# A change to a kernel

A Trainium2 kernel in raw Bass. Each change is traced through the code before it is run; then its result is given, and at the end why.

## The inputs

From the reference program:

~~~python
D_MODEL = 1024
BATCH = 1
SEQ = 256
DEPTH = 2
DEC_BATCH = 1
DEC_SEQ = 32
PAST_LEN = 256
CHUNK = 64
N_AB_LAYERS = (DEPTH + 1) // 2
N_RET_LAYERS = DEPTH // 2
EPS = 1e-6
GLA_HEADS = 4
GLA_DK = 64
GLA_DV = 128
GLA_QK = GLA_HEADS * GLA_DK
A_WIDTH = GLA_HEADS * GLA_DV
GLA_GATE_RANK = 16
GLA_TAU = 16.0
A_COLS = 2 * GLA_QK + A_WIDTH + GLA_GATE_RANK + A_WIDTH
A_SPLITS = [GLA_QK, 2 * GLA_QK, 2 * GLA_QK + A_WIDTH, 2 * GLA_QK + A_WIDTH + GLA_GATE_RANK]
RWKV_HEADS = 8
RWKV_N = 64
B_WIDTH = RWKV_HEADS * RWKV_N
RWKV_DECAY_LORA = 64
RWKV_A_LORA = 64
RWKV_GATE_LORA = 128
RWKV_GN_EPS = 64e-5
B_COLS = 3 * B_WIDTH + RWKV_DECAY_LORA + RWKV_A_LORA + RWKV_GATE_LORA
B_SPLITS = [B_WIDTH, 2 * B_WIDTH, 3 * B_WIDTH, 3 * B_WIDTH + RWKV_DECAY_LORA,
            3 * B_WIDTH + RWKV_DECAY_LORA + RWKV_A_LORA]
RET_HEADS = 4
RET_DK = D_MODEL // RET_HEADS
RET_DV = 2 * D_MODEL // RET_HEADS
RET_QK = RET_HEADS * RET_DK
RET_V = RET_HEADS * RET_DV
D_FF = 2816
~~~

The reference program's inputs, by name, type and shape:

~~~text
x_prompt: float32 [1, 256, 1024]
x_sample: float32 [1, 32, 1024]
state_gla: float32 [1, 1, 4, 64, 128]
state_rwkv: float32 [1, 1, 8, 64, 64]
state_shift: float32 [1, 1, 1, 1792]
state_ret: float32 [1, 1, 4, 256, 512]
norm_mix: float32 [2, 1024]
norm_ffn: float32 [2, 1024]
norm_final: float32 [1024]
ab_w_in: float32 [1, 1024, 3344]
ab_w_out: float32 [1, 1024, 1024]
gla_w_gate2: float32 [1, 16, 256]
gla_b_gate: float32 [1, 256]
gla_norm: float32 [1, 128]
rwkv_mu: float32 [1, 1792]
rwkv_w0: float32 [1, 512]
rwkv_w2: float32 [1, 64, 512]
rwkv_a0: float32 [1, 512]
rwkv_a2: float32 [1, 64, 512]
rwkv_g2: float32 [1, 128, 512]
rwkv_k_k: float32 [1, 512]
rwkv_k_a: float32 [1, 512]
rwkv_r_k: float32 [1, 8, 64]
rwkv_gn_g: float32 [1, 512]
rwkv_gn_b: float32 [1, 512]
ret_w_in: float32 [1, 1024, 6144]
ret_gn_g: float32 [1, 2048]
ret_gn_b: float32 [1, 2048]
ret_w_out: float32 [1, 2048, 1024]
ffn_w1: float32 [1, 1024, 2816]
ffn_w3: float32 [1, 1024, 2816]
ffn_w2: float32 [1, 2816, 1024]
moe_router: float32 [1, 1024, 8]
moe_w1: float32 [1, 8, 1024, 2816]
moe_w3: float32 [1, 8, 1024, 2816]
moe_w2: float32 [1, 8, 2816, 1024]
~~~

## The kernel

This version passes the check below. Parts that the changes do not touch are left out, as marked.

~~~python
from contextlib import ExitStack
import numpy as np
import concourse.bass as bass
from concourse import mybir
from concourse.alu_op_type import AluOpType as ALU
ACT = mybir.ActivationFunctionType
F32 = mybir.dt.float32
I32 = mybir.dt.int32
AX_X = mybir.AxisListType.X
P = 128
D, KD = 1024, 8
TP, TS = 256, 32
T = TP + TS
C = 32
NCH = T // C
GROUPS = [(0, 128), (128, 128), (256, 32)]
DFF = 2816
KF = DFF // P
NEXP = 8
QA, KA, VA, GA, OGA = 0, 256, 512, 1024, 1040
B0 = 1552
RB, KB, VB, LORA = B0, B0 + 512, B0 + 1024, B0 + 1536
RING = 3
RINGX = 11
CAP = 112
EPS = 1e-6
SMALL_LOADS = 8
def const_layout():
    at, n = {}, 0
    for name, w in (("ident", 128), ("ones", 128), ("heads", 128), ("incl_t", 256), ("strict_incl_t", 256),
                    ("strict", 128), ("scan", T), ("chunk", 4), ("ident64", 64), ("cos", T), ("sin", T),
                    ("ret_mask", 4 * 256), ("ret_k", 3 * 4), ("ret_q", 4 * 32), ("cols", 128), ("before", 128)):
        at[name] = (n, w)
        n += w
    return at, n
def const_array():
    at, n = const_layout()
    c = np.zeros((P, n), np.float32)
    def put(name, a):
        o, w = at[name]
        c[:, o:o + w] = np.asarray(a, np.float64).reshape(P, w).astype(np.float32)
# ... lines 42 to 51 left out
    put("scan", np.tile((np.arange(T) % C != 0)[None], (P, 1)))
# ... lines 53 to 66 left out
    put("ret_q", np.tile((gam[:, None] ** (np.arange(32)[None] + 1)).reshape(1, -1), (P, 1)))
    put("cols", np.tile(np.arange(P)[None], (P, 1)))
    put("before", i[:, None] < i[None, :])
    return c
ROWS = [("norm_mix", 16), ("norm_ffn", 16), ("norm_final", 8), ("gla_b_gate", 2), ("gla_norm", 1), ("rwkv_mu", 14),
        ("rwkv_w0", 4), ("rwkv_a0", 4), ("rwkv_k_k", 4), ("rwkv_k_a", 4), ("rwkv_r_k", 4), ("rwkv_gn_g", 4),
        ("rwkv_gn_b", 4), ("state_shift", 14), ("ret_gn_g", 16), ("ret_gn_b", 16)]
VEC = {}
# ... lines 75 to 80 left out
NVEC = _n
class Tally:
    def __init__(self, sem, name=""):
        self.sem, self.name, self.base, self.k, self.i, self.per = sem, name, 0, 0, None, 0
    def enter(self, i, per):
        self.base, self.k, self.i, self.per = self.base + self.k, 0, i, per
    def leave(self, n):
        assert self.k in (0, self.per), (self.name, self.k, self.per)
        self.base, self.k, self.i = self.base + self.per * n, 0, None
    def value(self, d=0):
        v = self.base + self.k + d
        return v if self.i is None else self.i * self.per + v
    def low(self, d=0):
        return self.base + self.k + d
    def made(self, ins, n=1):
        ins.then_inc(self.sem, n)
        self.k += n
        return ins
    def wait(self, eng, d=0):
        eng.wait_ge(self.sem, self.value(d))
    def next(self, eng, n=1):
        self.k += n
        eng.wait_ge(self.sem, self.value())
    def link(self, eng, ins):
        self.made(ins)
        eng.wait_ge(self.sem, self.value())
SEMAPHORES = """
# ... lines 108 to 112 left out
    rw_ghs rw_mn rw_z rw_yi rw_mns rw_state rw_step rw_zs rw_ys rw_final rw_y rw_mean rw_ysq rw_var rw_read
    shifts_turned mixed abo_added ffn_silu ffn_made ffn_added ret_done ret_evac ret_vturned ret_rotated
    ret_kturned ret_scores ret_vtok ret_ktok ret_att ret_state_in ret_o ret_states ret_stated_p ret_stated_s
    ret_osb ret_mean ret_osq ret_var reto_added logits frames_turned picked placed frames_tok x_give x_taken
    x_h x_gave x_read x_y x_added x_out x_ready y_turned roots eps_set lora_raw lora_shifted act_chain gate_log
    gate_sums gate_exps decay_sums decay_exps gla_og gla_root rw_kroot rw_yis rw_out rw_centred rw_root
    shifts_out ret_buffer ret_centred ret_root logits_centred logits_exp x_silu y_copied y_stored dve_chain
    round_end stored
"""
GLA_PER = dict(unit_used=6, gla_evac=6, gla_feats=1, gla_scores=1, gla_turned=3, gla_vt=3, gla_kx=3, gla_updates=3,
               gla_masked=1, gla_states=1, gla_o=1, gla_osq=1, gla_osum=1, gla_read=1, gla_og=1, gla_root=1, dve_chain=12)
RW_PER = dict(unit_used=3, rw_evac=3, rw_ksq=1, rw_ksum=1, rw_state_in=1, rw_state_turned=1, rw_feats=1, rw_turned=3,
# ... lines 125 to 128 left out
FFN_PER = dict(unit_used=6, first_block=6, ffn_made=6, ffn_silu=6)
DOWN_PER = dict(unit_used=3)
RET_PER = dict(unit_used=6, first_block=6, ret_done=1, ret_evac=12, ret_vturned=1, ret_rotated=1, ret_kturned=1, ret_scores=1,
               ret_vtok=1, ret_ktok=1, ret_att=1, ret_state_in=16, ret_o=1, ret_states=1, ret_stated_p=1, ret_stated_s=1, ret_osb=1, ret_mean=1,
               ret_osq=1, ret_var=1, ret_centred=1, ret_root=1, ret_buffer=1, dve_chain=5)
X_PER = dict(x_give=1, x_taken=1, x_h=1, x_gave=1, x_read=11, slot_free=33, x_y=1, x_added=8, x_out=8, x_silu=11)
def program(nc, a, o):
    with ExitStack() as ctx:
        layer0 = ExitStack()
        def sb(name, shape, where=ctx, dt=F32):
            return where.enter_context(nc.sbuf_tensor(name, shape, dt))
        ps = ctx.enter_context(nc.psum_tensor("ps", [P, 8, 512], F32))
        sem = {}
        for name in SEMAPHORES.split():
            sem[name] = ctx.enter_context(nc.semaphore(name))
        x_arrived = [ctx.enter_context(nc.semaphore(f"expert_weights_arrived_{s}")) for s in range(RINGX)]
        arrived = [ctx.enter_context(nc.semaphore(f"weights_arrived_{s}")) for s in range(RING)]
# ... lines 146 to 150 left out
        xT = sb("xT", [P, KD, T])
# ... lines 152 to 155 left out
        def K(name, lo=0, n=None):
            at, w = const_layout()[0][name]
            return const[:, at + lo:at + (w if n is None else lo + n)]
        def V(name, j=0, n=1):
            return vec[:, VEC[name][0] + j:VEC[name][0] + j + n]
        epsb = sb("epsb", [P, 8])
        def eps(e):
            return epsb[:, (EPS, 64e-5, None, 1e-5).index(e):][:, 0:1]
        def one():
            return epsb[:, 2:3]
        def chunks(ap):
            return ap.rearrange("p (c t) -> p c t", t=C)
# ... lines 168 to 170 left out
        L = layer0
# ... lines 172 to 185 left out
        G = ExitStack()
# ... lines 187 to 220 left out
        F = ExitStack()
# ... lines 222 to 224 left out
        R = ExitStack()
# ... lines 226 to 240 left out
        X = ExitStack()
        xring = sb("xring", [P, RINGX, KD * 256], X)
        htok = sb("htok", [P, 3, D], X)
        top = sb("top", [P, 3, 8], X)
        topi = sb("topi", [P, 3, 8], X, mybir.dt.uint32)
        topf = sb("topf", [P, 3, 8], X)
        prob = sb("prob", [P, 3, NEXP], X)
        pick = sb("pick", [P, 3, NEXP], X)
        gate = sb("gate", [P, 3, NEXP], X)
        place = sb("place", [P, 3, NEXP], X)
        small = sb("small", [P, 16], X)
        counts = sb("counts", [P, NEXP], X)
        rounds = sb("rounds", [1, 1], X, I32)
        take_f = sb("take_f", [P, 3, CAP], X)
        give_f = sb("give_f", [P, 3, CAP], X)
        giveT = sb("giveT", [CAP, T], X)
        hx = sb("hx", [P, KD, CAP], X)
        gx_ = sb("gx_", [P, KF, CAP], X)
        xsil = sb("xsil", [P, 2, 2 * CAP], X)
        yx = sb("yx", [CAP, D], X)
        X.close()
        ytok = htok
        W_IN = a["ab_w_in"][0].rearrange("(k p) n -> p k n", p=P)
        W_OUT = a["ab_w_out"][0].rearrange("(k p) n -> p k n", p=P)
        W1, W3, W2, W_RET, W_RETO = (a[n][0].rearrange("(k p) n -> p k n", p=P) for n in ("ffn_w1", "ffn_w3", "ffn_w2", "ret_w_in", "ret_w_out"))
        X1, X3, X2 = (a[n][0].rearrange("e (k p) n -> e p k n", p=P) for n in ("moe_w1", "moe_w3", "moe_w2"))
        def norm_columns(r):
            return [V("norm_mix", 0, 8), V("norm_ffn", 0, 8), V("norm_mix", 8, 8), V("norm_ffn", 8, 8), V("norm_final", 0, 8)][r]
        def count_rounds(eng):
            return eng.value_load(rounds[0:1, 0:1], min_val=1, max_val=-(-T // CAP))
        block = ctx.enter_context(nc.Block())
        @block.sync
        def _(sp):
            used = Tally(sem["unit_used"], "unit_used")
            unit = [0, None, 0]
            def load(parts):
                sent, i, per = unit
                if sent >= RING or i is not None:
                    need = max(sent - RING + 1, 1)
                    sp.wait_ge(sem["unit_used"], need if i is None else i * per + need)
                slot = sent % RING
                for n, (dst, src) in enumerate(parts):
                    sp.dma_start(dst(slot), src).then_inc(arrived[slot], 16)
                unit[0] += 1
            def columns(w, c0, n, k0=0):
                return [(lambda s: ring[:, s, 0:KD * n].rearrange("p (k n) -> p k n", k=KD), w[:, k0:k0 + KD, bass.ds(c0, n)])]
# ... lines 287 to 310 left out
            def down(k, half):
                return [(lambda s: ring[:, s, 0:1024].rearrange("p (k n) -> p k n", k=2), W2[:, k, 512 * half:512 * half + 512])]
# ... lines 313 to 327 left out
            for j in range(4):
                for kh in range(2):
                    load(columns(W_RETO, 256 * j, 256, KD * kh))
            sp.wait_ge(sem["slot_free"], RINGX)
            sp.wait_ge(sem["ret_stored"], 32 * 4)
            sp.wait_ge(sem["rounds_known"], 1)
            with sp.Fori(0, count_rounds(sp)) as r:
                with sp.Fori(0, NEXP) as e:
                    turn = r * NEXP + e
                    for k in range(33):
                        sp.wait_ge(sem["slot_free"], turn * 33 + (k + 1))
                        if k < 22:
                            w = X3 if k % 2 else X1
# ... lines 341 to 347 left out
        def _(pe):
            t = {n: Tally(s, n) for n, s in sem.items()}
            unit = [0, None, 0]
            def take():
                k, i, per = unit
                v = 16 * (k // RING + 1)
                pe.wait_ge(arrived[k % RING], v if i is None else i * (16 * per // RING) + v)
                unit[0] += 1
                return k % RING
            def gemm(out, slot, c0, width, rhs, start=True, stop=True, ks=KD, m=P):
                w = ring[:, slot, 0:ks * width].rearrange("p (k n) -> p k n", k=ks)
                for k in range(ks):
                    ins = nc.tensor.matmul(out, w[:, k, c0:c0 + m], rhs[:, k, :], start=start and k == 0, stop=stop and k == ks - 1)
                return ins
            def enter(i, per, units):
                for n, p in per.items():
                    t[n].enter(i, p)
                unit[1:] = [i, units]
            def leave(n, per):
                for name in per:
                    t[name].leave(n)
                unit[0] += (n - 1) * unit[2]
                unit[1:] = [None, 0]
            def norm():
                t["squares"].next(pe)
                for k in range(KD):
                    ins = nc.tensor.matmul(ps[:, 7, 0:T], K("ones"), yT[:, k, :], start=k == 0, stop=k == KD - 1)
                t["square_sums"].made(ins)
                t["normed"].next(pe)
            pe.wait_ge(sem["in_const"], 16)
            pe.wait_ge(sem["in_rows"], 16 * len(ROWS))
            nc.tensor.transpose(ps[:, 0, 0:99], rows[0:99, 0, :], K("ident")[0:99, 0:99])
# ... lines 380 to 385 left out
                    ins = nc.tensor.transpose(ps[:, 2 + k % 4, g0:g0 + n], xrow[0:n, g, k * P:(k + 1) * P], K("ident")[0:n, 0:n])
# ... lines 387 to 409 left out
            t["lora_out"].k = 4
            t["lora_out"].wait(pe)
            with pe.Fori(0, 2) as i:
                enter(i, GLA_PER, 6)
                for b in range(6):
                    if b >= 2:
                        t["gla_evac"].wait(pe, b - 1)
                    s = take()
                    t["unit_used"].made(gemm(ps[:, b % 2, 0:T], s, 0, 128, hT))
# ... lines 419 to 428 left out
                        ins = nc.tensor.transpose(ps[0:n, 4 + g, j * P:(j + 1) * P], src, K("ident"))
# ... lines 430 to 452 left out
                nc.tensor.matmul(ps[:, 3, 0:T], K("ones"), go[:, 0, :], start=True, stop=True)
# ... lines 454 to 471 left out
                        ins = nc.tensor.transpose(ps[0:n, 5 + g, j * P:(j + 1) * P], src[:, g0:g0 + n], K("ident"))
# ... lines 473 to 492 left out
                def square(level, g, n, both):
                    for h in range(2):
                        if level == 0:
                            plain, turned = rpw[0:n, 0, g, h, 0, 0:n], rsc[0:n, g, h, 0, 0:n]
                        else:
                            plain, turned = (rpw[0:n, level % 2, g, h, x, 0:n] for x in range(2))
                        ins = nc.tensor.matmul(ps[0:n, 2 + g, 256 * h:256 * h + n], turned, plain, start=True, stop=True)
                        if both:
                            ins = nc.tensor.matmul(ps[0:n, 2 + g, 256 * h + 128:256 * h + 128 + n], plain, turned, start=True, stop=True)
                    t["rw_squared"].made(ins)
# ... lines 503 to 561 left out
                    ins = nc.tensor.transpose(ps[:, 2 + s2, 0:P], rst[:, slot, :], K("ident"))
# ... lines 563 to 582 left out
            def ffn_up(first):
                for b in range(4):
                    if not first:
                        t["ffn_silu" if b < 2 else "ffn_made"].next(pe)
                    if b % 2 == 0:
                        s = take()
                    t["unit_used" if b % 2 else "first_block"].made(gemm(ps[:, b, 0:T], s, 128 * (b % 2), 256, hT))
# ... lines 590 to 596 left out
            def ffn_down(k, half, first, last):
                s = take()
                w = ring[:, s, 0:1024].rearrange("p (k n) -> p k n", k=2)
                for x in range(2):
                    for n in range(4):
                        ins = nc.tensor.matmul(ps[:, 4 - 4 * half + n, 0:T], w[:, x, n * P:(n + 1) * P], gT[:, k + x, :],
                                               start=first and x == 0, stop=last and x == 1)
                t["unit_used"].made(ins)
                return ins
# ... lines 606 to 616 left out
            with pe.Fori(0, 4) as i:
                enter(i, RET_PER, 6)
                for b in range(12):
                    if b == 0:
                        t["ret_done"].wait(pe, 1)
                    if b >= 4:
                        t["ret_evac"].wait(pe, b - 3)
                    if b % 2 == 0:
                        s = take()
# ... lines 626 to 629 left out
                        ins = nc.tensor.transpose(ps[0:n, 4 + g, j * P:(j + 1) * P], rvf[:, j, g0:g0 + n], K("ident"))
# ... lines 631 to 634 left out
                        ins = nc.tensor.transpose(ps[0:n, g // 2, (2 * (g % 2) + j) * P:(2 * (g % 2) + j + 1) * P], rrot[:, 2 + j, g0:g0 + n], K("ident"))
# ... lines 636 to 663 left out
                    ins = nc.tensor.matmul(ps[:, 0, 0:T], K("ones"), ro[:, j, :], start=j == 0, stop=j == 3)
# ... lines 665 to 667 left out
                    ins = nc.tensor.matmul(ps[:, 1, 0:T], K("ones"), rosq[:, j, :], start=j == 0, stop=j == 3)
                t["ret_var"].made(ins)
                t["ret_done"].k += 1
            leave(4, RET_PER)
            t["ret_done"].wait(pe, 1)
            for j in range(4):
                for kh in range(2):
                    s = take()
                    for c in range(2):
                        b = 2 * j + c
                        if b >= 4 and kh == 0:
                            pe.wait_ge(sem["reto_added"], b - 3)
                        ins = gemm(ps[:, 3 + b % 4, 0:T], s, 128 * c, 256, yR[:, KD * kh:KD * kh + KD, :], start=kh == 0, stop=kh == 1)
                        t["unit_used" if c else "first_block"].made(ins)
            pe.wait_ge(sem["reto_added"], 8)
            norm()
            for g, (g0, n) in enumerate(GROUPS):
# ... lines 685 to 691 left out
                    ins = nc.tensor.transpose(ps[0:n, 1 + 2 * g + k // 4, (k % 4) * P:(k % 4 + 1) * P], hT[:, k, g0:g0 + n], K("ident"))
            t["frames_turned"].made(ins)
            t["picked"].next(pe)
            for g, (g0, n) in enumerate(GROUPS):
                for g2 in range(g):
                    nc.tensor.matmul(ps[0:n, 7, 8 * g:8 * g + 8], K("ones", 0, n), pick[:, g2, :], start=g2 == 0, stop=False)
                nc.tensor.matmul(ps[0:n, 7, 8 * g:8 * g + 8], K("before", 0, n)[0:n], pick[0:n, g, :], start=g == 0, stop=True)
            for g, (g0, n) in enumerate(GROUPS):
                ins = nc.tensor.matmul(ps[:, 7, 32:40], K("ones")[0:n], pick[0:n, g, :], start=g == 0, stop=g == 2)
            t["placed"].made(ins)
            pe.wait_ge(sem["rounds_known"], 1)
            pe.wait_ge(sem["frames_tok"], 1)
            with pe.Fori(0, count_rounds(pe)) as r:
                with pe.Fori(0, NEXP) as e:
                    turn = r * NEXP + e
                    enter(turn, X_PER, 33)
                    def x_take(k):
                        pe.wait_ge(x_arrived[k % RINGX], turn * 48 + 16 * (k // RINGX + 1))
                        return k % RINGX
                    t["x_give"].next(pe)
                    for k in range(KD):
                        for g, (g0, n) in enumerate(GROUPS):
                            ins = nc.tensor.matmul(ps[:, 4 + k // 4, (k % 4) * CAP:(k % 4 + 1) * CAP], htok[0:n, g, k * P:(k + 1) * P], take_f[0:n, g, :], start=g == 0, stop=g == 2)
                    t["x_taken"].made(ins)
                    t["x_h"].next(pe)
                    for g, (g0, n) in enumerate(GROUPS):
                        ins = nc.tensor.transpose(ps[0:CAP, 4, g0:g0 + n], give_f[0:n, g, :], K("ident", 0, n)[0:n])
                    t["x_gave"].made(ins)
                    for j in range(KF // 2):
                        for x in range(2):
                            s = x_take(2 * j + x)
# ... lines 723 to 726 left out
                                for k in range(KD):
                                    ins = nc.tensor.matmul(ps[:, 2 * (j % 2) + x, c * CAP:(c + 1) * CAP], w[:, k, c * P:(c + 1) * P], hx[:, k, :], start=k == 0, stop=k == KD - 1)
                            t["slot_free"].made(ins)
                    for j in range(KF // 2):
                        s = x_take(22 + j)
                        w = xring[:, s, :].rearrange("p (k n) -> p k n", k=2)
                        if j == 0:
                            t["x_read"].next(pe, 2)
                        for x in range(2):
                            for c in range(2):
                                ins = nc.tensor.matmul(ps[0:CAP, 6 + c, :], gx_[:, 2 * j + x, :], w[:, x, 512 * c:512 * c + 512], start=j == 0 and x == 0, stop=j == 10 and x == 1)
                        t["slot_free"].made(ins)
                    t["x_y"].next(pe)
                    for k in range(KD):
                        if k >= 2:
                            t["x_added"].next(pe)
                        t["x_out"].made(nc.tensor.matmul(ps[:, 4 + k % 2, 0:T], yx[:, k * P:(k + 1) * P], giveT[:, :], start=True, stop=True))
                    t["x_added"].next(pe, 2)
            pe.wait_ge(sem["x_ready"], 4)
            norm()
            for g, (g0, n) in enumerate(GROUPS):
                for k in range(KD):
                    ins = nc.tensor.transpose(ps[0:n, 1 + 2 * g + k // 4, (k % 4) * P:(k % 4 + 1) * P], hT[:, k, g0:g0 + n], K("ident"))
                t["y_turned"].made(ins)
        @block.scalar
        def _(act):
            t = {n: Tally(s, n) for n, s in sem.items()}
            A = nc.scalar.activation
            def enter(i, per):
                for n, p in per.items():
                    t[n].enter(i, p)
            def leave(n, per):
                for name in per:
                    t[name].leave(n)
            def norm(r):
                t["x_ready"].next(act)
                t["squares"].made(A(yT[:, :, :], xT[:, :, :], ACT.Square))
                t["square_sums"].next(act)
                t["roots"].made(A(rstd[:, 0, :], ps[:, 7, 0:T], ACT.Sqrt, bias=eps(EPS), scale=1.0 / D))
# ... lines 766 to 784 left out
            act.dma_start(rw_in[:, :, :], a["state_rwkv"][0, 0].rearrange("(q h) v k -> (h v) q k", q=4)).then_inc(sem["in_lora"], 16)
            act.wait_ge(sem["eps_set"], 1)
            for k in range(KD):
                t["x_turned"].next(act)
# ... lines 789 to 793 left out
            t["roots"].made(A(rstd[:, 0, :], ps[:, 7, 0:T], ACT.Sqrt, bias=eps(EPS), scale=1.0 / D))
# ... lines 795 to 825 left out
            with act.Fori(0, 2) as i:
                enter(i, GLA_PER)
                for b in range(6):
# ... lines 829 to 832 left out
                    t["gla_evac"].made(ins)
                t["gla_evac"].wait(act)
                t["gla_og"].made(A(go[:, 2:4, :], gx[:, 4:6, :], ACT.Sigmoid))
                for g, (g0, n) in enumerate(GROUPS):
# ... lines 837 to 892 left out
            def ffn_up(first):
                for b in range(2):
                    t["unit_used" if b else "first_block"].next(act)
                    if not first:
                        t["ffn_made"].next(act)
                    t["ffn_silu"].made(A(fsil[:, b, :], ps[:, b, 0:T], ACT.Silu))
                t["unit_used"].k += 1
                t["first_block"].k += 1
# ... lines 901 to 910 left out
            with act.Fori(0, 4) as i:
                enter(i, RET_PER)
                t["ret_done"].wait(act, 1)
                for b in range(12):
                    t["unit_used" if b % 2 else "first_block"].next(act)
# ... lines 916 to 930 left out
            leave(4, RET_PER)
            act.wait_ge(sem["reto_added"], 8)
            norm(3)
            act.wait_ge(sem["ret_stored"], 32 * 4)
# ... lines 935 to 941 left out
            t["frames_tok"].made(ins)
            act.wait_ge(sem["rounds_known"], 1)
            t["slot_free"].k = RINGX
            with act.Fori(0, count_rounds(act)) as r:
                with act.Fori(0, NEXP) as e:
                    enter(r * NEXP + e, X_PER)
                    t["x_taken"].next(act)
                    for x in range(2):
                        ins = A(hx[:, 4 * x:4 * x + 4, :], ps[:, 4 + x, 0:4 * CAP].rearrange("p (k n) -> p k n", k=4), ACT.Copy)
                    t["x_h"].made(ins)
                    t["x_gave"].next(act)
                    A(giveT[:, :], ps[0:CAP, 4, 0:T], ACT.Copy)
                    for j in range(KF // 2):
                        t["slot_free"].next(act)
                        if j >= 2:
                            t["x_read"].next(act)
                        t["x_silu"].made(A(xsil[:, j % 2, :], ps[:, 2 * (j % 2), 0:2 * CAP], ACT.Silu))
                        t["slot_free"].k += 1
                    t["x_read"].k += 2
                    t["slot_free"].next(act, 11)
                    A(yx[:, 0:512], ps[0:CAP, 6, :], ACT.Copy)
                    t["x_y"].made(A(yx[:, 512:D], ps[0:CAP, 7, :], ACT.Copy))
            norm(4)
# ... lines 965 to 972 left out
        def _(dve):
            t = {n: Tally(s, n) for n, s in sem.items()}
            v = nc.vector
            def enter(i, per):
                for n, p in per.items():
                    t[n].enter(i, p)
            def leave(n, per):
                for name in per:
                    t[name].leave(n)
            def link(ins):
                t["dve_chain"].link(dve, ins)
            def tt(out, x, y, op=ALU.mult):
                return v.tensor_tensor(out, x, y, op)
            def stt(out, x, s, y, op0, op1):
                return v.scalar_tensor_tensor(out=out, in0=x, scalar=s, in1=y, op0=op0, op1=op1)
            def norm(r):
                t["roots"].next(dve)
                link(v.reciprocal(rstd[:, 1, :], rstd[:, 0, :]))
                w = norm_columns(r)
                for k in range(KD):
                    ins = stt(hT[:, k, :], xT[:, k, :], w[:, k:k + 1], rstd[:, 1, :], ALU.mult, ALU.mult)
                t["normed"].made(ins)
# ... lines 995 to 1018 left out
            t["gate_out"].made(ins)
            t["gate_out"].wait(dve)
            link(v.tensor_scalar(gz[:, 2], gz[:, 0], 0.0, None, ALU.min))
            t["gate_log"].next(dve)
# ... lines 1023 to 1082 left out
            with dve.Fori(0, 4) as i:
# ... lines 1084 to 1121 left out
                for g, (g0, n) in enumerate(GROUPS):
# ... lines 1123 to 1129 left out
                    t["rw_scored"].made(ins)
                t["rw_scored"].wait(dve)
                for g, (g0, n) in enumerate(GROUPS):
                    ins = tt(rq[0:n, 0, g, :, 0:n], rsc[0:n, g, :, 0, 0:n], K("ident", 0, n)[0:n].unsqueeze(1).to_broadcast([n, 2, n]), ALU.add)
                t["rw_q"].made(ins)
                t["rw_q"].wait(dve)
                for level in range(1, 5):
                    for g, (g0, n) in enumerate(GROUPS):
                        t["rw_grow"].next(dve)
                        src = ps[0:n, 5 + g, 0:256].rearrange("p (h t) -> p h t", h=2)[:, :, 0:n]
                        t["rw_grown"].made(tt(rq[0:n, level % 2, g, :, 0:n], src, rq[0:n, (level - 1) % 2, g, :, 0:n], ALU.add))
                    t["rw_grown"].wait(dve)
                for g, (g0, n) in enumerate(GROUPS):
                    nch, c0 = n // C, g0 // C
# ... lines 1144 to 1150 left out
                    t["rw_mns"].made(ins)
                t["rw_mns"].wait(dve)
                t["rw_state"].made(v.tensor_copy(rst[:, 1, :], rnw[:, 0, :]))
                for c in (8, 1, 2, 3, 4, 5, 6, 7):
# ... lines 1155 to 1167 left out
                t["rw_root"].next(dve)
                t["rw_centred"].wait(dve)
                link(v.reciprocal(rt[:, 3, :], rt[:, 2, :]))
                link(tt(rt[:, 0, :], rt[:, 0, :], rt[:, 3, :]))
# ... lines 1172 to 1189 left out
            def ffn_up(pair):
                t["first_block"].k += 1
                t["unit_used"].k += 1
                for b in range(2):
                    t["ffn_silu"].next(dve)
                    t["unit_used" if b else "first_block"].next(dve)
                    t["ffn_made"].made(tt(gT[:, bass.ds(pair * 2 + b, 1), :], fsil[:, b:b + 1, :], ps[:, 2 + b:3 + b, 0:T]))
# ... lines 1197 to 1210 left out
            with dve.Fori(0, 4) as i:
# ... lines 1212 to 1247 left out
                link(v.reciprocal(rstd[:, 1, :], rstd[:, 0, :]))
                t["ret_centred"].wait(dve)
                link(tt(ro[:, :, :], ro[:, :, :], rstd[:, 1, :].unsqueeze(1).to_broadcast([P, 4, T])))
                for j in range(4):
                    ins = v.tensor_scalar(ro[:, j, :], ro[:, j, :], vec[:, bass.ds(i * 4 + (VEC["ret_gn_g"][0] + j), 1)],
                                          vec[:, bass.ds(i * 4 + (VEC["ret_gn_b"][0] + j), 1)], ALU.mult, ALU.add)
                link(ins)
                t["ret_evac"].wait(dve)
                t["ret_done"].made(tt(yR[:, bass.ds(i * 4, 4), :], ro[:, :, :], rgf[:, :, :]))
            leave(4, RET_PER)
# ... lines 1258 to 1288 left out
                ins = v.tensor_copy(topf[0:n, g, 0:2], topi[0:n, g, 0:2])
            link(ins)
            for g, (g0, n) in enumerate(GROUPS):
                v.tensor_scalar(pick[0:n, g, :], K("cols", 0, 8)[0:n], topf[0:n, g, 0:1], None, ALU.is_equal)
                ins = v.tensor_scalar(gate[0:n, g, :], K("cols", 0, 8)[0:n], topf[0:n, g, 1:2], None, ALU.is_equal)
            link(ins)
            for g, (g0, n) in enumerate(GROUPS):
                ins = tt(pick[0:n, g, :], pick[0:n, g, :], gate[0:n, g, :], ALU.add)
                tt(small[0:n, 9 + g:10 + g], top[0:n, g, 0:1], top[0:n, g, 1:2], ALU.add)
            t["picked"].made(v.memset(epsb[:, 4:5], 0.0))
            t["picked"].wait(dve)
            for g, (g0, n) in enumerate(GROUPS):
                ins = v.reciprocal(small[0:n, 12 + g:13 + g], small[0:n, 9 + g:10 + g])
            link(ins)
            for g, (g0, n) in enumerate(GROUPS):
                ins = stt(gate[0:n, g, :], prob[0:n, g, :], small[0:n, 12 + g:13 + g], pick[0:n, g, :], ALU.mult, ALU.mult)
            link(ins)
            t["placed"].next(dve)
            for g, (g0, n) in enumerate(GROUPS):
                v.tensor_copy(place[0:n, g, :], ps[0:n, 7, 8 * g:8 * g + 8])
            link(v.tensor_reduce(small[:, 0:1], ps[:, 7, 32:40], AX_X, ALU.max))
            link(v.tensor_scalar(small[:, 1:2], small[:, 0:1], float(CAP), 1.0, ALU.is_gt, ALU.add))
            link(stt(small[:, 2:3], small[:, 0:1], 2.0 * CAP, small[:, 1:2], ALU.is_gt, ALU.add))
            t["rounds_known"].made(v.tensor_copy(rounds[0:1, 0:1], small[0:1, 2:3]))
            t["rounds_known"].wait(dve)
            t["slot_free"].k = RINGX
            with dve.Fori(0, count_rounds(dve)) as r:
                with dve.Fori(0, NEXP) as e:
                    enter(r * NEXP + e, X_PER)
                    for g, (g0, n) in enumerate(GROUPS):
                        v.tensor_scalar(take_f[0:n, g, :], K("cols", 0, CAP)[0:n], place[0:n, g, bass.ds(e, 1)], pick[0:n, g, bass.ds(e, 1)], ALU.is_equal, ALU.mult)
                        ins = v.tensor_scalar(give_f[0:n, g, :], K("cols", 0, CAP)[0:n], place[0:n, g, bass.ds(e, 1)], gate[0:n, g, bass.ds(e, 1)], ALU.is_equal, ALU.mult)
                    t["x_give"].made(ins)
                    for j in range(KF // 2):
                        t["x_silu"].next(dve)
                        t["slot_free"].next(dve, 2)
                        t["x_read"].made(tt(gx_[:, 2 * j:2 * j + 2, :], xsil[:, j % 2, :].rearrange("p (c n) -> p c n", c=2),
                                            ps[:, 2 * (j % 2) + 1, 0:2 * CAP].rearrange("p (c n) -> p c n", c=2)))
                    t["slot_free"].k += 11
                    for k in range(KD):
                        t["x_out"].next(dve)
                        t["x_added"].made(tt(xT[:, k, :], ps[:, 4 + k % 2, 0:T], xT[:, k, :], ALU.add))
                for g, (g0, n) in enumerate(GROUPS):
                    ins = v.tensor_scalar(place[0:n, g, :], place[0:n, g, :], float(CAP), None, ALU.subtract)
                ins.then_inc(sem["round_end"], 1)
                dve.wait_ge(sem["round_end"], r + 1)
            t["x_ready"].made(v.memset(epsb[:, 4:5], 0.0))
            norm(4)
        @block.gpsimd
        def _(pool):
# ... lines 1339 to 1342 left out
            for s2, (og, orw, osh) in enumerate(((o[2], o[3], o[4]), (o[6], o[7], o[8]))):
                pool.dma_start(og[0, 0].rearrange("(q h) k v -> (h k) q v", q=2), gla_out[:, :, s2, :]).then_inc(sem["stored"], 16)
                pool.dma_start(orw[0, 0].rearrange("(q h) v k -> (h v) q k", q=4), rw_out[:, :, s2, :]).then_inc(sem["stored"], 16)
                pool.dma_start(osh[0, 0].rearrange("a (j p) -> (a j) p", p=P), shifto[14 * s2:14 * s2 + 14, :]).then_inc(sem["stored"], 16)
            pool.wait_ge(sem["normed"], 3)
            pool.dma_start(rS0[:, :, :], a["state_ret"][0, 0, 0].rearrange("(x k) v -> k x v", x=2)).then_inc(sem["ret_state_in"], 16)
            pool.sem_inc(sem["ret_buffer"], 1)
            def store(i):
                for s2, dst in enumerate((o[5], o[9])):
                    pool.dma_start(dst[0, 0, bass.ds(i, 1)][0].rearrange("(x k) v -> k x v", x=2), rS[:, s2, :, :]).then_inc(sem["ret_stored"], 16)
            with pool.Fori(0, 3) as i:
                pool.wait_ge(sem["ret_stated_p"], i + 1)
                pool.wait_ge(sem["ret_stated_s"], i + 1)
                store(i)
                pool.wait_ge(sem["ret_o"], i + 1)
                pool.dma_start(rS0[:, :, :], a["state_ret"][0, 0, bass.ds(i + 1, 1)][0].rearrange("(x k) v -> k x v", x=2)).then_inc(sem["ret_state_in"], 16)
                pool.wait_ge(sem["ret_stored"], i * 32 + 32)
                pool.sem_inc(sem["ret_buffer"], 1)
            pool.wait_ge(sem["ret_stated_p"], 4)
            pool.wait_ge(sem["ret_stated_s"], 4)
            store(3)
            pool.wait_ge(sem["stored"], 16 * 6)
            pool.wait_ge(sem["ret_stored"], 32 * 4)
_OUTS = [(1, TP, D), (1, TS, D), (1, 1, 4, 64, 128), (1, 1, 8, 64, 64), (1, 1, 1, 1792), (1, 1, 4, 256, 512),
         (1, 1, 4, 64, 128), (1, 1, 8, 64, 64), (1, 1, 1, 1792), (1, 1, 4, 256, 512)]
def kernel(**inputs):
# ... lines 1369 to 1372 left out
    for name, value in inputs.items():
        arr = np.ascontiguousarray(value)
        arrays[f"in_{name}"] = arr
        args[name] = nc.dram_tensor(f"in_{name}", arr.shape, F32, kind="ExternalInput").ap()
    arrays["in_const"] = const_array()
    args["const"] = nc.dram_tensor("in_const", arrays["in_const"].shape, F32, kind="ExternalInput").ap()
    outs = [nc.dram_tensor(f"out_{i}", shape, F32, kind="ExternalOutput").ap() for i, shape in enumerate(_OUTS)]
# ... lines 1380 to 1383 left out
~~~

## The check

Each version is built for the chip and then run in the instruction-level simulator with its race detector on. The run must end, and the outputs must be finite and agree with the reference within bounds. A version can fail by a data race, a semaphore race, a deadlock, NaN or inf, wrong values, a read of memory that it has not written, or a refusal by the build. The simulator fills memory that was never written with NaN and refuses most reads of bytes that still belong to an earlier tile.

## Change 1, to the kernel above

~~~diff
--- before.py
+++ after.py
@@ -113,11 +113,11 @@
     rw_ghs rw_mn rw_z rw_yi rw_mns rw_state rw_step rw_zs rw_ys rw_final rw_y rw_mean rw_ysq rw_var rw_read
     shifts_turned mixed abo_added ffn_silu ffn_made ffn_added ret_done ret_evac ret_vturned ret_rotated
     ret_kturned ret_scores ret_vtok ret_ktok ret_att ret_state_in ret_o ret_states ret_stated_p ret_stated_s
-    ret_osb ret_mean ret_osq ret_var reto_added logits frames_turned picked placed frames_tok x_give x_taken
-    x_h x_gave x_read x_y x_added x_out x_ready y_turned roots eps_set lora_raw lora_shifted act_chain gate_log
+    ret_osb ret_mean ret_osq ret_var reto_added logits frames_turned picked placed frames_tok x_taken x_added
+    x_out x_give x_h x_read x_y x_ready y_turned roots eps_set lora_raw lora_shifted act_chain gate_log
     gate_sums gate_exps decay_sums decay_exps gla_og gla_root rw_kroot rw_yis rw_out rw_centred rw_root
     shifts_out ret_buffer ret_centred ret_root logits_centred logits_exp x_silu y_copied y_stored dve_chain
-    round_end stored
+    places_moved stored
 """
 GLA_PER = dict(unit_used=6, gla_evac=6, gla_feats=1, gla_scores=1, gla_turned=3, gla_vt=3, gla_kx=3, gla_updates=3,
                gla_masked=1, gla_states=1, gla_o=1, gla_osq=1, gla_osum=1, gla_read=1, gla_og=1, gla_root=1, dve_chain=12)
@@ -131,7 +131,7 @@
 RET_PER = dict(unit_used=6, first_block=6, ret_done=1, ret_evac=12, ret_vturned=1, ret_rotated=1, ret_kturned=1, ret_scores=1,
                ret_vtok=1, ret_ktok=1, ret_att=1, ret_state_in=16, ret_o=1, ret_states=1, ret_stated_p=1, ret_stated_s=1, ret_osb=1, ret_mean=1,
                ret_osq=1, ret_var=1, ret_centred=1, ret_root=1, ret_buffer=1, dve_chain=5)
-X_PER = dict(x_give=1, x_taken=1, x_h=1, x_gave=1, x_read=11, slot_free=33, x_y=1, x_added=8, x_out=8, x_silu=11)
+X_PER = dict(x_give=1, x_taken=1, x_h=1, x_read=11, slot_free=33, x_y=1, x_added=8, x_out=8, x_silu=11)
 def program(nc, a, o):
     with ExitStack() as ctx:
         layer0 = ExitStack()
@@ -245,9 +245,9 @@
         topi = sb("topi", [P, 3, 8], X, mybir.dt.uint32)
         topf = sb("topf", [P, 3, 8], X)
         prob = sb("prob", [P, 3, NEXP], X)
-        pick = sb("pick", [P, 3, NEXP], X)
+        pick = sb("pick", [P, 3, NEXP + 1], X)
         gate = sb("gate", [P, 3, NEXP], X)
-        place = sb("place", [P, 3, NEXP], X)
+        place = sb("place", [P, 3, NEXP + 1], X)
         small = sb("small", [P, 16], X)
         counts = sb("counts", [P, NEXP], X)
         rounds = sb("rounds", [1, 1], X, I32)
@@ -694,29 +694,33 @@
             t["picked"].next(pe)
             for g, (g0, n) in enumerate(GROUPS):
                 for g2 in range(g):
-                    nc.tensor.matmul(ps[0:n, 7, 8 * g:8 * g + 8], K("ones", 0, n), pick[:, g2, :], start=g2 == 0, stop=False)
-                nc.tensor.matmul(ps[0:n, 7, 8 * g:8 * g + 8], K("before", 0, n)[0:n], pick[0:n, g, :], start=g == 0, stop=True)
-            for g, (g0, n) in enumerate(GROUPS):
-                ins = nc.tensor.matmul(ps[:, 7, 32:40], K("ones")[0:n], pick[0:n, g, :], start=g == 0, stop=g == 2)
+                    nc.tensor.matmul(ps[0:n, 7, 8 * g:8 * g + 8], K("ones", 0, n), pick[:, g2, 0:NEXP], start=g2 == 0, stop=False)
+                nc.tensor.matmul(ps[0:n, 7, 8 * g:8 * g + 8], K("before", 0, n)[0:n], pick[0:n, g, 0:NEXP], start=g == 0, stop=True)
+            for g, (g0, n) in enumerate(GROUPS):
+                ins = nc.tensor.matmul(ps[:, 7, 32:40], K("ones")[0:n], pick[0:n, g, 0:NEXP], start=g == 0, stop=g == 2)
             t["placed"].made(ins)
             pe.wait_ge(sem["rounds_known"], 1)
             pe.wait_ge(sem["frames_tok"], 1)
-            with pe.Fori(0, count_rounds(pe)) as r:
+            def gather():
+                for k in range(KD):
+                    for g, (g0, n) in enumerate(GROUPS):
+                        ins = nc.tensor.matmul(ps[:, 4 + k // 4, (k % 4) * CAP:(k % 4 + 1) * CAP], htok[0:n, g, k * P:(k + 1) * P], take_f[0:n, g, :], start=g == 0, stop=g == 2)
+                t["x_taken"].made(ins)
+            def scatter(k):
+                if k >= 2:
+                    t["x_added"].next(pe)
+                t["x_out"].made(nc.tensor.matmul(ps[:, 4 + k % 2, 0:T], yx[:, k * P:(k + 1) * P], giveT[:, :], start=True, stop=True))
+            t["x_give"].next(pe)
+            gather()
+            n_rounds = count_rounds(pe)
+            with pe.Fori(0, n_rounds) as r:
                 with pe.Fori(0, NEXP) as e:
                     turn = r * NEXP + e
                     enter(turn, X_PER, 33)
                     def x_take(k):
                         pe.wait_ge(x_arrived[k % RINGX], turn * 48 + 16 * (k // RINGX + 1))
                         return k % RINGX
-                    t["x_give"].next(pe)
-                    for k in range(KD):
-                        for g, (g0, n) in enumerate(GROUPS):
-                            ins = nc.tensor.matmul(ps[:, 4 + k // 4, (k % 4) * CAP:(k % 4 + 1) * CAP], htok[0:n, g, k * P:(k + 1) * P], take_f[0:n, g, :], start=g == 0, stop=g == 2)
-                    t["x_taken"].made(ins)
                     t["x_h"].next(pe)
-                    for g, (g0, n) in enumerate(GROUPS):
-                        ins = nc.tensor.transpose(ps[0:CAP, 4, g0:g0 + n], give_f[0:n, g, :], K("ident", 0, n)[0:n])
-                    t["x_gave"].made(ins)
                     for j in range(KF // 2):
                         for x in range(2):
                             s = x_take(2 * j + x)
@@ -727,21 +731,34 @@
                                 for k in range(KD):
                                     ins = nc.tensor.matmul(ps[:, 2 * (j % 2) + x, c * CAP:(c + 1) * CAP], w[:, k, c * P:(c + 1) * P], hx[:, k, :], start=k == 0, stop=k == KD - 1)
                             t["slot_free"].made(ins)
+                        if j == 1:
+                            t["x_y"].next(pe)
+                        if 1 <= j <= 4:
+                            scatter(2 * j - 2)
+                            scatter(2 * j - 1)
+                    t["x_added"].next(pe, 2)
+                    t["x_read"].next(pe)
+                    t["x_give"].next(pe)
+                    for g, (g0, n) in enumerate(GROUPS):
+                        ins = nc.tensor.transpose(ps[0:CAP, 2, g0:g0 + n], give_f[0:n, g, :], K("ident", 0, n)[0:n])
+                    gather()
                     for j in range(KF // 2):
                         s = x_take(22 + j)
                         w = xring[:, s, :].rearrange("p (k n) -> p k n", k=2)
                         if j == 0:
-                            t["x_read"].next(pe, 2)
+                            t["x_read"].next(pe)
                         for x in range(2):
                             for c in range(2):
                                 ins = nc.tensor.matmul(ps[0:CAP, 6 + c, :], gx_[:, 2 * j + x, :], w[:, x, 512 * c:512 * c + 512], start=j == 0 and x == 0, stop=j == 10 and x == 1)
                         t["slot_free"].made(ins)
-                    t["x_y"].next(pe)
-                    for k in range(KD):
-                        if k >= 2:
-                            t["x_added"].next(pe)
-                        t["x_out"].made(nc.tensor.matmul(ps[:, 4 + k % 2, 0:T], yx[:, k * P:(k + 1) * P], giveT[:, :], start=True, stop=True))
-                    t["x_added"].next(pe, 2)
+            for name in X_PER:
+                t[name].k = 0
+            enter(n_rounds * NEXP, X_PER, 33)
+            t["x_h"].next(pe)
+            t["x_y"].next(pe)
+            for k in range(KD):
+                scatter(k)
+            t["x_added"].next(pe, 2)
             pe.wait_ge(sem["x_ready"], 4)
             norm()
             for g, (g0, n) in enumerate(GROUPS):
@@ -942,15 +959,15 @@
             t["frames_tok"].made(ins)
             act.wait_ge(sem["rounds_known"], 1)
             t["slot_free"].k = RINGX
+            def keep_frames():
+                for x in range(2):
+                    ins = A(hx[:, 4 * x:4 * x + 4, :], ps[:, 4 + x, 0:4 * CAP].rearrange("p (k n) -> p k n", k=4), ACT.Copy)
+                t["x_h"].made(ins)
+            t["x_taken"].next(act)
+            keep_frames()
             with act.Fori(0, count_rounds(act)) as r:
                 with act.Fori(0, NEXP) as e:
                     enter(r * NEXP + e, X_PER)
-                    t["x_taken"].next(act)
-                    for x in range(2):
-                        ins = A(hx[:, 4 * x:4 * x + 4, :], ps[:, 4 + x, 0:4 * CAP].rearrange("p (k n) -> p k n", k=4), ACT.Copy)
-                    t["x_h"].made(ins)
-                    t["x_gave"].next(act)
-                    A(giveT[:, :], ps[0:CAP, 4, 0:T], ACT.Copy)
                     for j in range(KF // 2):
                         t["slot_free"].next(act)
                         if j >= 2:
@@ -958,6 +975,9 @@
                         t["x_silu"].made(A(xsil[:, j % 2, :], ps[:, 2 * (j % 2), 0:2 * CAP], ACT.Silu))
                         t["slot_free"].k += 1
                     t["x_read"].k += 2
+                    t["x_taken"].next(act)
+                    A(giveT[:, :], ps[0:CAP, 2, 0:T], ACT.Copy)
+                    keep_frames()
                     t["slot_free"].next(act, 11)
                     A(yx[:, 0:512], ps[0:CAP, 6, :], ACT.Copy)
                     t["x_y"].made(A(yx[:, 512:D], ps[0:CAP, 7, :], ACT.Copy))
@@ -1289,11 +1309,11 @@
                 ins = v.tensor_copy(topf[0:n, g, 0:2], topi[0:n, g, 0:2])
             link(ins)
             for g, (g0, n) in enumerate(GROUPS):
-                v.tensor_scalar(pick[0:n, g, :], K("cols", 0, 8)[0:n], topf[0:n, g, 0:1], None, ALU.is_equal)
+                v.tensor_scalar(pick[0:n, g, 0:NEXP], K("cols", 0, 8)[0:n], topf[0:n, g, 0:1], None, ALU.is_equal)
                 ins = v.tensor_scalar(gate[0:n, g, :], K("cols", 0, 8)[0:n], topf[0:n, g, 1:2], None, ALU.is_equal)
             link(ins)
             for g, (g0, n) in enumerate(GROUPS):
-                ins = tt(pick[0:n, g, :], pick[0:n, g, :], gate[0:n, g, :], ALU.add)
+                ins = tt(pick[0:n, g, 0:NEXP], pick[0:n, g, 0:NEXP], gate[0:n, g, :], ALU.add)
                 tt(small[0:n, 9 + g:10 + g], top[0:n, g, 0:1], top[0:n, g, 1:2], ALU.add)
             t["picked"].made(v.memset(epsb[:, 4:5], 0.0))
             t["picked"].wait(dve)
@@ -1301,37 +1321,56 @@
                 ins = v.reciprocal(small[0:n, 12 + g:13 + g], small[0:n, 9 + g:10 + g])
             link(ins)
             for g, (g0, n) in enumerate(GROUPS):
-                ins = stt(gate[0:n, g, :], prob[0:n, g, :], small[0:n, 12 + g:13 + g], pick[0:n, g, :], ALU.mult, ALU.mult)
+                ins = stt(gate[0:n, g, :], prob[0:n, g, :], small[0:n, 12 + g:13 + g], pick[0:n, g, 0:NEXP], ALU.mult, ALU.mult)
             link(ins)
             t["placed"].next(dve)
             for g, (g0, n) in enumerate(GROUPS):
-                v.tensor_copy(place[0:n, g, :], ps[0:n, 7, 8 * g:8 * g + 8])
+                v.tensor_copy(place[0:n, g, 0:NEXP], ps[0:n, 7, 8 * g:8 * g + 8])
+                v.tensor_scalar(place[0:n, g, NEXP:NEXP + 1], ps[0:n, 7, 8 * g:8 * g + 1], float(CAP), None, ALU.subtract)
+                v.tensor_copy(pick[0:n, g, NEXP:NEXP + 1], pick[0:n, g, 0:1])
             link(v.tensor_reduce(small[:, 0:1], ps[:, 7, 32:40], AX_X, ALU.max))
             link(v.tensor_scalar(small[:, 1:2], small[:, 0:1], float(CAP), 1.0, ALU.is_gt, ALU.add))
             link(stt(small[:, 2:3], small[:, 0:1], 2.0 * CAP, small[:, 1:2], ALU.is_gt, ALU.add))
             t["rounds_known"].made(v.tensor_copy(rounds[0:1, 0:1], small[0:1, 2:3]))
             t["rounds_known"].wait(dve)
             t["slot_free"].k = RINGX
-            with dve.Fori(0, count_rounds(dve)) as r:
+            def take(e):
+                for g, (g0, n) in enumerate(GROUPS):
+                    ins = v.tensor_scalar(take_f[0:n, g, :], K("cols", 0, CAP)[0:n], place[0:n, g, bass.ds(e, 1)], pick[0:n, g, bass.ds(e, 1)], ALU.is_equal, ALU.mult)
+                return ins
+            def add(k):
+                t["x_out"].next(dve)
+                t["x_added"].made(tt(xT[:, k, :], ps[:, 4 + k % 2, 0:T], xT[:, k, :], ALU.add))
+            t["x_give"].made(take(0))
+            t["x_taken"].k += 1
+            v.memset(yx[:, :], 0.0)
+            t["x_y"].made(v.memset(giveT[:, :], 0.0))
+            n_rounds = count_rounds(dve)
+            with dve.Fori(0, n_rounds) as r:
                 with dve.Fori(0, NEXP) as e:
                     enter(r * NEXP + e, X_PER)
+                    t["x_taken"].wait(dve)
                     for g, (g0, n) in enumerate(GROUPS):
-                        v.tensor_scalar(take_f[0:n, g, :], K("cols", 0, CAP)[0:n], place[0:n, g, bass.ds(e, 1)], pick[0:n, g, bass.ds(e, 1)], ALU.is_equal, ALU.mult)
-                        ins = v.tensor_scalar(give_f[0:n, g, :], K("cols", 0, CAP)[0:n], place[0:n, g, bass.ds(e, 1)], gate[0:n, g, bass.ds(e, 1)], ALU.is_equal, ALU.mult)
-                    t["x_give"].made(ins)
+                        v.tensor_scalar(give_f[0:n, g, :], K("cols", 0, CAP)[0:n], place[0:n, g, bass.ds(e, 1)], gate[0:n, g, bass.ds(e, 1)], ALU.is_equal, ALU.mult)
+                    t["x_give"].made(take(e + 1))
                     for j in range(KF // 2):
                         t["x_silu"].next(dve)
                         t["slot_free"].next(dve, 2)
                         t["x_read"].made(tt(gx_[:, 2 * j:2 * j + 2, :], xsil[:, j % 2, :].rearrange("p (c n) -> p c n", c=2),
                                             ps[:, 2 * (j % 2) + 1, 0:2 * CAP].rearrange("p (c n) -> p c n", c=2)))
+                        if 1 <= j <= 4:
+                            add(2 * j - 2)
+                            add(2 * j - 1)
                     t["slot_free"].k += 11
-                    for k in range(KD):
-                        t["x_out"].next(dve)
-                        t["x_added"].made(tt(xT[:, k, :], ps[:, 4 + k % 2, 0:T], xT[:, k, :], ALU.add))
                 for g, (g0, n) in enumerate(GROUPS):
                     ins = v.tensor_scalar(place[0:n, g, :], place[0:n, g, :], float(CAP), None, ALU.subtract)
-                ins.then_inc(sem["round_end"], 1)
-                dve.wait_ge(sem["round_end"], r + 1)
+                ins.then_inc(sem["places_moved"], 1)
+                dve.wait_ge(sem["places_moved"], r + 1)
+            for name in X_PER:
+                t[name].k = 0
+            enter(n_rounds * NEXP, X_PER)
+            for k in range(KD):
+                add(k)
             t["x_ready"].made(v.memset(epsb[:, 4:5], 0.0))
             norm(4)
         @block.gpsimd
~~~

### Trace

1. Hunks in order.
   - SEMAPHORES: `x_gave` goes, a few names move, `round_end` becomes `places_moved`.
   - X_PER: loses `x_gave`.
   - `pick` and `place`: grow to 9 columns.
   - PE, counting matmuls: read columns `0:NEXP`.
   - PE, experts: `gather()` runs once ahead of the loop, then after phase 1 of each turn. `scatter(k)` (banks 4, 5) moves to j = 1..4 of the next turn, with a tail after the loop. The give transposes go to bank 2.
   - ACT: `keep_frames()` runs before the loop and late in each turn, and `giveT` is copied from bank 2.
   - DVE: column 8 of `place`/`pick`, `take(0)`, memsets of `yx` and `giveT`, `take(e + 1)`, adds at j = 1..4, and a tail of adds.

2. Tally bases. `enter` sets base = base + k.
   - PE enters with x_give base 1 and x_taken base 1. In turn t it waits x_h at t+1 and x_give at t+2, and its gather raises x_taken to t+2.
   - ACT has x_taken base 1 and waits t+2. Its x_h is 1 before the loop and t+2 after turn t.
   - DVE makes x_give 1 with `take(0)` and t+2 in turn t. `t["x_taken"].k += 1` gives base 1, so `t["x_taken"].wait(dve)` is t+1.
   - For t = 0 the waits are x_h 1, x_give 2, x_taken 1 (DVE) and 2 (ACT). For t = 7 they are 8, 9, 8 and 9. All match what has been made.

3. x_y is raised by two engines. DVE's `giveT` memset makes the first, ACT one per turn. PE waits t+1 at j == 1. Could ACT's increment meet the wait for 1? ACT's x_y in turn 0 follows `t["slot_free"].next(act, 11)`, which needs phase 2 of turn 0, and PE issues phase 2 after passing x_y ≥ 1. So value 1 comes from DVE only and value t+1 from ACT's turn t-1.

4. x_out and x_added, 8 per turn. `scatter(0)` and `scatter(1)` have no x_added wait, and `scatter(2..7)` wait 8t+1..8t+6. Then `next(pe, 2)` reaches 8t+8. DVE adds 0,1 at j=1 through 6,7 at j=4. Hang test:
   - At j=2 PE needs add(0), which DVE issues after its j=1 product. That product needs slot_free for four units and x_silu 2, all from units PE has already issued.
   - At j=4 `scatter(6)` needs x_added 8t+5, which is add(4), issued after DVE's j=3 product. PE has issued j=3.
   - At j=10 nothing new is required.
   - At the start of turn t, DVE's x_taken t+1 came from the previous gather.
   - ACT's x_taken t+2 needs PE past x_give t+2, which DVE makes at the turn's start.
   No cycle appears.

5. x_read on PE. Lines 723 to 726 are left out. The old `next(pe, 2)` had to reach 11 per turn, since X_PER has 11, so nine waits stand in phase 1 (j = 2..10). The new single waits give 10 and then 11. x_read 10 is DVE's j=9 product, which follows x_silu of j=9, so ACT's read of bank 2 and DVE's read of bank 3 are over before the transposes write bank 2. j=10 uses banks 0 and 1, and x_read 11 is awaited before phase 2 reads `gx_`.

6. Is bank 2 free again for j=1 of the next turn? ACT copies `giveT` from bank 2 before `keep_frames` raises x_h to t+2, and PE opens turn t+1 by waiting for t+2. Between engines the PSUM rule of the Trainium skill is by bank and quadrant. Here no two engines meet in bank 2.

7. Banks 4 and 5.
   - Gather writes follow x_added 8t+8, so DVE has read every scatter.
   - ACT reads them after x_taken, and PE's next scatter comes after x_h.
   - The two-bank alternation of scatters is held by x_added k-1.
   - Ahead of the loop, the first gather follows `frames_tok`, so the frame transposes in banks 1 to 6 have been evacuated.
   - Banks 6 and 7: ACT reads them before x_y t+2, and PE passes that at j == 1 of the next turn, before phase 2.

8. SBUF reuse.
   - `hx`: ACT rewrites it after x_taken. The last phase 1 matmul precedes gather on PE, and the Trainium skill's TensorE page says matmuls complete in program order.
   - `giveT` and `yx`: read by this turn's scatters, before the same x_taken. ACT overwrites both later. DVE's memsets precede x_y 1, which PE passed before x_taken 2.
   - `take_f` and `give_f`: DVE rewrites them after x_taken t+1, which covers the gather and transposes of turn t-1.
   - `gx_`: DVE's next j=0 write waits for slot_free of the next phase 1, behind phase 2.

9. The new memsets touch buffers of X, a scope that can share bytes with the closed R scope. Could a store of `rS` still be reading them? ACT waits `ret_stored` 128 before the left-out lines 935 to 941. The exponentials behind `logits_exp` appear to lie there, with the DVE side in the left-out 1258 to 1288. `take_f`, in the same scope, was already written by DVE at this point under the same ordering. The printed lines show nothing weaker for `yx` and `giveT`, though this edge is not fully visible. PE's and ACT's uses of R precede `reto_added` 8 and `picked`.

10. Values at turn 0. PE scatters zeros by zeros into banks 4 and 5, and DVE adds 0 to `xT`. Both memsets cover the full tiles, so no NaN enters.
    - Turn t+1 then scatters `yx` and `giveT` of turn t, which belong to the same expert.
    - `hx` for turn t+1 comes from `take(e + 1)`.
    - At e = 7, column 8 is read: `place[8] = place[0] - CAP` and `pick[8] = pick[0]`.
    - The round-end subtraction runs over `place[0:n, g, :]`, nine columns. So in round r column 8 is p - (r+1)·112, exactly column 0 of round r+1.
    - After the last round the gather picks nothing or leftover zeros; its `hx` is never used. `htok` is unchanged throughout.

11. First writes and bounds. `place` column 8 reads one PSUM operand (bank 7, after `placed`), and DVE may read PSUM. `pick` column 8 copies column 0 after the `picked` wait. `link(v.tensor_reduce(...))` comes behind both, before `take`. `bass.ds(e + 1, 1)` reaches 8 at most, within 9 columns. `gate` is indexed with e only. Growth is 24 bytes a partition.

12. Round end: the subtraction raises `places_moved` and DVE waits r+1 before the next turn's scalar reads. The name is in SEMAPHORES, and `x_gave` has no remaining user in the printed lines.

13. Tails. `t[name].k = 0` then `enter(n_rounds * NEXP, ...)` keeps the base, so with N turns PE waits x_h N+1 (ACT made 1+N) and x_y N+1 (made 1+N).
    - x_added waits run 8N+1 to 8N+8, and DVE's x_out waits run 8N+1 to 8N+8. They match.
    - `n_rounds * NEXP` is the same kind of expression as `r * NEXP`.
    - The last expert's output lands before `x_ready`. The final norm's bank 7 and the transposes in banks 1 to 6 come behind x_y, x_h and x_added. `htok`, reused as `ytok`, had its last gather read before x_taken.

14. Weighing: counts, bank hand-offs and round arithmetic all close. The riskiest new access is the bank 2 transpose against ACT's j=9 Silu read, closed by the added `t["x_read"].next(pe)`. Residual doubt sits in the early memsets of `yx`/`giveT` and in the left-out phase 1 lines. The forecast is that the version passes.

Verdict before the run: it passes the check (chance of passing: 86 in 100).

### Result

The version passed the check.

## Why change 1 passed

A near version failed with a data race:

~~~text
RaceCondition: Single-core race (core 0)
WRITE(take_f) without proper synchronization with prior op READ(take_f) which is PE instruction #2578, but this WRITE is only synchronized with PE instructions through #2568.
Prior Instruction I-2149 :  PE Matmult out=[dt.float32@ps_set+2384:[[4096, 128], [1, 112]]] in=[dt.float32@take_f_set:[[336, 128], [1, 112]], dt.float32@htok_set+384:[[3072, 128], [1, 128]]] start_tensor_calc=True stop_tensor_calc=False tile_size=(128, 128) tile_position=(0, 0) 
[cut]
~~~

From that version to this one:

~~~diff
--- before.py
+++ after.py
@@ -752,4 +752,6 @@
                                 ins = nc.tensor.matmul(ps[0:CAP, 6 + c, :], gx_[:, 2 * j + x, :], w[:, x, 512 * c:512 * c + 512], start=j == 0 and x == 0, stop=j == 10 and x == 1)
                         t["slot_free"].made(ins)
+            for name in X_PER:
+                t[name].k = 0
             enter(n_rounds * NEXP, X_PER, 33)
             t["x_h"].next(pe)
@@ -1341,4 +1343,5 @@
                 t["x_added"].made(tt(xT[:, k, :], ps[:, 4 + k % 2, 0:T], xT[:, k, :], ALU.add))
             t["x_give"].made(take(0))
+            t["x_taken"].k += 1
             v.memset(yx[:, :], 0.0)
             t["x_y"].made(v.memset(giveT[:, :], 0.0))
@@ -1364,4 +1367,6 @@
                 ins.then_inc(sem["places_moved"], 1)
                 dve.wait_ge(sem["places_moved"], r + 1)
+            for name in X_PER:
+                t[name].k = 0
             enter(n_rounds * NEXP, X_PER)
             for k in range(KD):
~~~

The new overlap makes DVE build `take_f` for the next expert while PE may still be gathering with the current one. PE gathers once before the loop with the result of `take(0)`, and DVE enters turn 0 and overwrites the same buffer through `take(e + 1)`.

The write is held back by `t["x_taken"].wait(dve)`. Its value depends on the base. `t["x_taken"].k += 1` before the loop makes `enter` carry base 1, so turn t waits for t+1, the count reached by the gather that read the current `take_f`.

Without that line the wait is t. At turn 0 it asks for 0 and orders nothing after the first gather, and each later turn is one gather short. The near version's message fits: WRITE(take_f) against READ(take_f) by PE instruction #2578, a gather matmul with `htok` as its other input, while the write is synchronized with PE only through #2568.

The `t[name].k = 0` lines guard another place. They stop the last turn's counts from being added to the base a second time. Without them PE's tail would wait for x_h N+2 after N turns, when only N+1 increments are made. That follows from `Tally.enter` in the code and was not run separately.

The deciding rule, that a write must be ordered after the earlier read, comes from the message. The counts come from the code.

On a chip. No chip run of this version is shown, and a pass in the simulator leaves that open.

The trace in hindsight. The forecast was right. Step 2 decided it, by giving DVE base 1 and the wait t+1 from `t["x_taken"].k += 1`. Step 8 applied that wait to `take_f`. Step 14 ranked the bank 2 transpose as riskiest, while the near version broke at `take_f`, which the trace had closed earlier.

Step 5 inferred the nine x_read waits from left-out lines. Step 9 rested on left-out lines for the memsets. The pass settles both doubts for the simulator only.

To carry over. When a buffer's first fill and first read move ahead of a loop, recount on every engine the base that its semaphore tally carries into turn 0, including an engine that only waits on that semaphore, and recount again where the tally is re-entered after the loop.
